# A change to a kernel

A Trainium2 kernel in raw Bass. Each change is traced through the code before it is run; then its result is given, and at the end why.

## The inputs

From the reference program:

~~~python
D_MODEL = 2048
BATCH = 1
SEQ = 256
DEPTH = 2
BLOCK_Q = 128
RMS_EPS = 1e-6
ROPE_THETA = 10000.0
MASK_VALUE = -1e30
DA_HEADS = 8
DA_QK_DIM = 128
DA_V_DIM = 2 * DA_QK_DIM
DA_WIDTH = DA_HEADS * DA_V_DIM
LAMBDA_STD = 0.1
SB_HEADS = 16
SB_HEAD_DIM = 128
SB_WIDTH = SB_HEADS * SB_HEAD_DIM
SEGMENT_SIZES = (
    2 * DA_HEADS * DA_QK_DIM,
    2 * DA_HEADS * DA_QK_DIM,
    DA_WIDTH,
    DA_WIDTH,
    SB_WIDTH,
    SB_WIDTH,
    SB_WIDTH,
    SB_WIDTH,
    D_MODEL,
    D_MODEL,
)
IN_COLS = sum(SEGMENT_SIZES)
N_META = 16
D_MIX = D_MODEL
CONV_W = D_MIX // 4
CONV_K = 31
HEAD_DIM = 64
N_HEADS = (D_MIX // 2) // HEAD_DIM
N_KV = 4
GROUP = N_HEADS // N_KV
ATT_W = N_HEADS * HEAD_DIM
KV_W = N_KV * HEAD_DIM
WINDOW = 128
BLOCK = 128
ROT_DIM = HEAD_DIM // 4
ROPE_THETA_2 = 500000.0
LRU_W = D_MIX // 4
LRU_HEADS = 8
LRU_HEAD_DIM = LRU_W // LRU_HEADS
LRU_CONV_K = 4
LRU_C = 8.0
IN_TOTAL = sum(IN_WIDTHS)
OUT_IN = CONV_W + ATT_W + LRU_W
LN_EPS = 1e-5
def setup_inputs(seed=0):
    out = dict(first_inputs(seed))
    for name, value in second_inputs(seed + 1).items():
        if name != "x":
            out[name + "_2"] = value
    return out
def setup_inputs(seed=0):
    import zlib
    import numpy as np
    out = dict(_drawn_inputs(seed))
    spreads = {}
    factors = {'norm_gain': 3.489,
     'qk_q_gain': 8.0,
     'qk_k_gain': 8.0,
     'lambda_k2': 7.725,
     'subln_gain': 8.0,
     'ln_in_g_2': 2.858,
     'conv_dw_b_2': 8.0,
     'conv_ln_g_2': 52.799,
     'conv_ln_b_2': 51.985,
     'conv_pw_b_2': 38.121,
     'attn_sinks_2': 45.672,
     'lru_conv_b_2': 8.0,
     'lru_ba_2': 200.0,
     'lru_bx_2': 64.0,
     'ln_in_b_2': 4.047}
    for name, (base, spread) in spreads.items():
        noise = np.random.default_rng([zlib.crc32(name.encode()), seed]).standard_normal(out[name].shape)
        drawn = base * np.exp(spread * noise) if base else spread * noise
        out[name] = __import__('jax').numpy.asarray(drawn.astype(out[name].dtype))
    for name, factor in factors.items():
        out[name] = (out[name] * factor).astype(out[name].dtype)
    return out
~~~

## The kernel

This version passes the check below. Parts that the changes do not touch are left out, as marked.

~~~python
from contextlib import ExitStack
import itertools
import math
import numpy as np
import concourse.bass as bass
from concourse import mybir
F32 = mybir.dt.float32
F32R = mybir.dt.float32r
ACT = mybir.ActivationFunctionType
ALU = mybir.AluOpType
AX = mybir.AxisListType
P = 128
DEPTH = 2
D = 2048
SEQ = 256
KC = D // P
NT = SEQ // P
HALF = 1024
RING = 4
HALVES = D * 512 // P // HALF
HEADS = 16
# ... lines 22 to 32 stand in the diff
R_COLS = R_SUBLN + 2 * P
META = 16
TOK = META + SEQ
# ... lines 36 to 42 left out
HALVES2 = HALVES * UNITS2
KEY, VAL, QUERY, CVAL, CGLU, RX, RGATE, AGATE, CGATE = 0, 2, 4, 12, 16, 20, 24, 28, 36
# ... lines 45 to 50 left out
FIRST = 6
FIRST_HALVES = FIRST * KC // 8
# ... lines 53 to 60 left out
E_MASK = E_SIN + TOK
# ... lines 62 to 105 left out
        self.at = 16512
    def place(self, name, shape, dt=F32, at=None):
        size = -(-4 * int(np.prod(shape[1:])) // 64) * 64
        offset = self.at if at is None else at
        if at is None:
            self.at += size
        return self.nc.alloc_sbuf_tensor_at(name, list(shape), dt, offset=offset)
    def psum(self, name, shape):
        return self.ctx.enter_context(self.nc.psum_tensor(name, list(shape), F32))
    def sem(self, name):
        return self.ctx.enter_context(self.nc.semaphore(name))
    def sems(self, name, n):
        return [self.sem(f"{name}{i}") for i in range(n)]
def build_program(nc, weights, x_in, consts1, params1, kept1, rope1, meta_in, ln_in, consts2, params2,
                  mats2, rows2, out):
    with ExitStack() as ctx:
        mem = Memory(nc, ctx)
        sem, sems = mem.sem, mem.sems
        raw = mem.place("raw", [P, RING, HALF])
# ... lines 125 to 127 left out
        work = mem.psum("work", [P, 4, 512])
        raw_loaded = sems("raw_loaded", RING)
        hi_ready = sem("hi_ready")
        split_ready = sem("split_ready")
# ... lines 132 to 135 left out
        hT = [mem.place(f"hT_{s}", [P, KC, SEQ], F32R) for s in ("hi", "lo")]
# ... lines 137 to 139 left out
        cst = mem.place("cst", [P, C_COLS])
        ropeC = mem.place("ropeC", [P, NT, 2, P])
        ropeS = mem.place("ropeS", [P, NT, 2, P])
        small = mem.place("small", [P, 96])
        kept = mem.place("kept", [P, DEPTH, KC + 2])
        rows_at = mem.at
# ... lines 146 to 152 stand in the diff
        TZ = mem.place("TZ", [P, NT, 256])
# ... lines 154 to 167 stand in the diff
        half_neg = small[:, 1:17]
        ssx, rstdx, half_rstdx = small[:, 20:22], small[:, 22:24], small[:, 76:78]
        lam_dot, lam_exp, neg_lam = small[:, 24:26], small[:, 26:28], small[:, 28:29]
        qk_ss, qk_rstd = small[:, 32:40], small[:, 40:48]
        neg_max, psums, precip = small[:, 48:52], small[:, 52:56], small[:, 56:60]
# ... lines 173 to 196 stand in the diff
        yT_turned, yT_hi, yT_lo, x_added = sem("yT_turned"), sem("yT_hi"), sem("yT_lo"), sem("x_added")
        mem.at = stack_base + 4 * NT * D
        F = mem.place("F", [P, KC, TOK])
        pj_at = mem.at
        PJ = mem.place("PJ", [P, 40, TOK])
# ... lines 202 to 204 left out
        mem.at = h2_at
        h2 = [mem.place(f"h2_{s}", [P, KC, TOK + 2], F32R) for s in ("hi", "lo")]
        LNT = mem.place("LNT", [P, 4, TOK])
# ... lines 208 to 217 left out
        IG = mem.place("IG", [P, 4, TOK])
# ... lines 219 to 225 left out
        mem.at = stack_base
# ... lines 227 to 263 left out
        pw_ready, pw_gated, y2_hi, y2_lo = sem("pw_ready"), sem("pw_gated"), sem("y2_hi"), sem("y2_lo")
        post_fsum, post_mean, post_shift, post_center, post_alpha, post_sq = (
            sem(n) for n in ("post_fsum", "post_mean", "post_shift", "post_center", "post_alpha", "post_sq"))
# ... lines 267 to 273 stand in the diff
            k = max(j, FROM[l])
# ... lines 275 to 297 left out
        def masking(l, c):
            parts = len(score_parts(l))
# ... lines 300 to 307 left out
        n_halves = weights.shape[0]
        def kind_of(l, i, kind):
# ... lines 310 to 321 stand in the diff
            return UNITS1 * m["l"] + step_units + (0 if this else 2)
        @block.sync
        def _(sp):
# ... lines 325 to 329 left out
            sp.dma_start(kept[:, :, :], kept1).then_inc(set_loaded, 16)
            for slot in range(RING):
                sp.dma_start(raw[:, slot, :], weights[slot]).then_inc(raw_loaded[slot], 16)
# ... lines 333 to 343 stand in the diff
            sp.wait_ge(out_stored, 8 * 16)
        @block.gpsimd
        def _(pool):
# ... lines 347 to 353 left out
            def rsqrt_mean(out_, sums, tmp, count, var_sem, value, rs_sem):
                scale(tmp, sums, 1.0 / count, RMS_EPS, ALU.mult, ALU.add).then_inc(var_sem, 1)
                pool.wait_ge(var_sem, value)
                pool.tensor_tensor(out_, tmp, half_neg[:, 0:tmp.shape[1]], ALU.pow).then_inc(rs_sem, 1)
            def layer_start(l):
# ... lines 359 to 369 left out
                scale(subln[:, :], par[:, R_SUBLN:R_SUBLN + 256], kept[:, l, KC + 1:KC + 2], None,
                                   ALU.mult).then_inc(tables_ready, 1)
                pool.wait_ge(x_ss, 2 * (l + 1))
# ... lines 373 to 391 stand in the diff
                pool.tensor_tensor(QN[:, :, :, :], QN[:, :, :, :], SQ[:, :, :, :], ALU.add).then_inc(rotating, 1)
                pool.wait_ge(rotating, 8 * m["k"] + 8)
                pool.wait_ge(qk_rs, m["k"] + 1)
                r = qk_rstd.rearrange("p (t a) -> p t a", t=NT).unsqueeze(3).to_broadcast([P, NT, 4, P])
                pool.tensor_tensor(QN[:, :, :, :], QN[:, :, :, :], r, ALU.mult).then_inc(qn_ready, 1)
            def silu_z(m):
# ... lines 398 to 401 left out
                if m["kind"] == "DA":
# ... lines 403 to 405 left out
                    pool.tensor_tensor(ZG[:, :, :], ZG[:, :, :], g, ALU.mult).then_inc(z_ready, 1)
                else:
                    pool.tensor_tensor(ZG[:, :, :], ZG[:, :, :], z, ALU.mult).then_inc(z_ready, 1)
# ... lines 409 to 421 stand in the diff
                with pool.Fori(0, 4) as j:
# ... lines 423 to 489 left out
        def _(act):
            def split(u, a, b):
                for s in range(a, b):
                    unit, slot, again = u + s // HALVES, s % RING, s % HALVES // RING
                    act.wait_ge(raw_loaded[slot], 16 * (2 * unit + again + 1))
                    if slot < RING - 1:
                        act.wait_ge(split_free[slot], 2 * unit + again)
                    elif again:
                        act.wait_ge(split_free[slot], unit + 1)
                    else:
                        act.wait_ge(acc_ready, unit)
                    act.activation(w_hi[:, slot, :], raw[:, slot, :], ACT.Copy).then_inc(hi_ready, 1)
            def split2(n):
                use, slot = HALVES * U2 + n, n % RING
# ... lines 504 to 518 left out
            def layer_start(l):
# ... lines 520 to 526 stand in the diff
                    h_hi(l, 0)
                    act.activation(w_hi[:, 0, 512:HALF], raw[:, 0, 512:HALF], ACT.Copy).then_inc(hi_ready, 1)
# ... lines 529 to 536 left out
            def first_step(m):
                l = m["l"]
                u = UNITS1 * l
                split(u, 8, 10)
                act.wait_ge(x_added, 4 * l)
                for t in range(NT):
                    act.activation(rows[:, t, :], X[:, t, :], ACT.Square, accum_out=ssx[:, t:t + 1]).then_inc(x_ss, 1)
                split(u, 10, 12)
# ... lines 545 to 555 stand in the diff
                act.wait_ge(acc_ready, u + 1)
                for t in range(NT):
                    ins = act.activation(VZ[:, t, :, :].rearrange("p a n -> p (a n)"), acc[:, 2 + t, :], ACT.Copy,
                                         scale=rstdx[:, t:t + 1])
                ins.then_inc(vz_evac, 1)
                act.wait_ge(vz_evac, m["n"] + 1)
                act.activation(TZ[:, :, :], VZ[:, :, 1, :], ACT.Tanh, scale=0.5).then_inc(z_tanh, 1)
            def evac_qk(m):
                u = first_unit(m, None)
                act.wait_ge(acc_ready, u + 1)
                for t in range(NT):
                    ins = act.activation(QK[:, t, :, :].rearrange("p a n -> p (a n)"), acc[:, t, :], ACT.Copy,
# ... lines 568 to 579 stand in the diff
                    for t, (lo, hi) in enumerate(((0, 256), (256, 384))):
                        c = 2 * t + a
                        act.activation(SM[:, a, lo:hi], SM[:, a, lo:hi], ACT.Exp, bias=neg_max[:, c:c + 1],
                                       accum_out=psums[:, c:c + 1]).then_inc(probs, 1)
# ... lines 584 to 640 stand in the diff
                for t in range(NT):
                    ins = act.activation(gate[b][:, t, :], acc[:, 2 * b + t, :], ACT.Tanh, scale=half_rstdx[:, t:t + 1])
                ins.then_inc(gate_tanh, 1)
# ... lines 644 to 654 left out
            for l in range(DEPTH):
                layer_start(l)
                layer_steps(act, l, first_step, step)
# ... lines 658 to 664 stand in the diff
                gates(l, 3)
# ... lines 666 to 946 left out
        def _(dve):
            def split(u, a, b):
                for s in range(a, b):
                    use = HALVES * u + s
                    dve.wait_ge(hi_ready, use + 1)
                    dve.tensor_tensor(w_lo[:, s % RING, :], raw[:, s % RING, :], w_hi[:, s % RING, :], ALU.subtract)\
                        .then_inc(split_ready, 1)
# ... lines 954 to 979 left out
            def first_step(m):
# ... lines 981 to 984 left out
                for a in range(2):
# ... lines 986 to 999 stand in the diff
                dve.tensor_reduce(qk_ss.rearrange("p (t a) -> p t a", t=NT), SQ[:, :, :, :], AX.X, ALU.add).then_inc(qk_sum, 1)
            def mask_scores(m):
                k = m["k"]
                dve.wait_ge(scored, m["n"] + 1)
                mask = cst[:, C_DAMASK:C_DAMASK + 384].unsqueeze(1).to_broadcast([P, 2, 384])
# ... lines 1005 to 1008 left out
            def mix_maps(m):
# ... lines 1010 to 1023 left out
            def copy_aT(m):
                dve.wait_ge(aT_turned, m["k"] + 1)
                dve.tensor_copy(AT[:, :], work[:, 0, 0:384]).then_inc(aT_copied, 1)
            def softplus(m):
# ... lines 1028 to 1084 stand in the diff
                y = rows[:, :, bass.ds(512 * j, 512)]
# ... lines 1086 to 1108 left out
            for l in range(DEPTH):
# ... lines 1110 to 1116 stand in the diff
                    gates(l, j)
# ... lines 1118 to 1618 left out
        def _(pe):
# ... lines 1620 to 1634 left out
            def halves(u, stat, a, b, parts=None, early=False):
                for s in range(a, b):
                    if parts is not None:
                        sem_, before = parts
                        pe.wait_ge(sem_, before + s + 1)
                    product(u + s // HALVES, stat, s % HALVES, s // HALVES, early)
# ... lines 1641 to 1652 left out
            def first_step(m):
                l = m["l"]
                u = UNITS1 * l
# ... lines 1656 to 1662 stand in the diff
                pe.wait_ge(qk_evac, m["n"])
# ... lines 1664 to 1670 left out
                if l == 0:
# ... lines 1672 to 1714 stand in the diff
                    pe.wait_ge(aT_copied, m["k"] + 1)
                    v = [VZ[:, t, 0, :] for t in range(NT)]
                    pe.matmul(work[:, 1, 0:256], AT[:, 256:384], v[0], start=True, stop=True)
# ... lines 1718 to 1762 stand in the diff
                halves(u, uaT, 0, 8)
# ... lines 1764 to 2072 left out
            for l in range(DEPTH):
# ... lines 2074 to 2098 left out
                for k in range(11, UNITS2):
                    for s in range(HALVES):
                        T = 4 * (k - 10) + s // 2
# ... lines 2102 to 2118 left out
def stack1_weights(w_in, w_a, w_b, w_out):
    cols, gates = stack1_columns()
    parts = [halves_of(w_in, cols)]
# ... lines 2122 to 2126 left out
    return parts
def stack1_consts():
# ... lines 2129 to 2143 stand in the diff
    inv = np.exp(-(np.arange(0, P, 2, dtype=np.float32) / np.float32(P)) * np.float32(math.log(10000.0)), dtype=np.float32)
    ang = (np.arange(SEQ, dtype=np.float32)[:, None] * inv[None, :]).astype(np.float32)
# ... lines 2146 to 2148 left out
    scale = np.array([P ** -0.5, 1.0], np.float32)
# ... lines 2150 to 2175 left out
    at = np.cumsum([0, conv, conv, conv, att, kv, kv, att, lru, lru])
# ... lines 2177 to 2186 left out
    first = w_in[:, cols[:FIRST].reshape(-1)].reshape(KC, P, FIRST, P).transpose(0, 2, 1, 3)
    first = first.reshape(FIRST_HALVES, 8, P, P).transpose(0, 2, 1, 3).reshape(FIRST_HALVES, P, HALF)
# ... lines 2189 to 2223 left out
    for at, w in ((M_WA, a["lru_wa_2"][l]), (M_WX, a["lru_wx_2"][l])):
# ... lines 2225 to 2234 left out
    weights = []
# ... lines 2236 to 2257 left out
        args.append(nc.dram_tensor(name, value.shape, mybir.dt.from_np(value.dtype), kind="ExternalInput").ap())
# ... lines 2259 to 2262 left out
~~~

## The check

Each version is built for the chip and then run in the instruction-level simulator with its race detector on. The run must end, and the outputs must be finite and agree with the reference within bounds. A version can fail by a data race, a semaphore race, a deadlock, NaN or inf, wrong values, a read of memory that it has not written, or a refusal by the build. The simulator fills memory that was never written with NaN and refuses most reads of bytes that still belong to an earlier tile.

## Change 1, to the kernel above

~~~diff
--- before.py
+++ after.py
@@ -22,11 +22,11 @@
 UNITS1 = 2 * HEADS + 16 + 4
 RMS_EPS = 1e-6
 MASK = -1e30
-C_ID, C_NEGTRI, C_NEGONE = 0, P, 2 * P
-C_DAMASK = 3 * P
-C_SBKEEP = 6 * P
-C_SBMASK = 9 * P
-C_COLS = 12 * P
+C_ID = 0
+C_DAMASK = P
+C_SBKEEP = 4 * P
+C_SBMASK = 7 * P
+C_COLS = 10 * P
 R_QK = 0
 R_LAM = R_QK + 4 * P
 R_SUBLN = R_LAM + 4 * P
@@ -146,7 +146,9 @@
         QK = mem.place("QK", [P, NT, 4, P])
         QT = mem.place("QT", [P, 4, SEQ])
         VZ = mem.place("VZ", [P, NT, 2, 256])
+        sm_at = mem.at
         SM = mem.place("SM", [P, 2, 384])
+        UB = mem.place("UB", [P, 4, 4, 32], at=sm_at)
         MX = mem.place("MX", [P, 2, 384])
         rows = mem.place("rows", [P, NT, D], at=rows_at)
         pair_at = mem.at
@@ -154,14 +156,20 @@
         ZG = mem.place("ZG", [P, NT, 256])
         yB = mem.place("yB", [P, NT, 512], at=pair_at)
         AT = mem.place("AT", [P, 384])
-        U = mem.place("U", [P, NT, 256])
+        u_at = mem.at
+        U = mem.place("U", [P, 2, NT, P])
+        UT = mem.place("UT", [P, 4, 4, 32], at=u_at)
         qn_at = mem.at
         QN = mem.place("QN", [P, NT, 4, P])
         sq_at = mem.at
         SQ = mem.place("SQ", [P, NT, 4, P])
+        QB = mem.place("QB", [P, 4, 8, 32], at=sq_at)
+        QL = mem.place("QL", [P, 4, 8, 32], at=qn_at)
+        qk_moved = nc.dram_tensor("qk_moved", (4, 32, 4, 256), F32).ap()
+        u_moved = nc.dram_tensor("u_moved", (4, 32, 4, P), F32).ap()
         gate = [mem.place("gate_a", [P, NT, 512], at=qn_at), mem.place("gate_b", [P, NT, 512], at=sq_at)]
-        sm_hi = mem.place("sm_hi", [P, 2, 384], F32R, at=qn_at)
-        sm_lo = mem.place("sm_lo", [P, 2, 384], F32R, at=sq_at)
+        WT = mem.place("WT", [P, 2, 384], at=sq_at)
+        CU = mem.place("CU", [P, 2, 384], at=qn_at)
         par = mem.place("par", [P, R_COLS], at=qn_at)
         assert rows_at + 16 * 1024 <= pair_at and mem.at <= 229368, mem.at
         ident = cst[:, C_ID:C_ID + P]
@@ -173,24 +181,25 @@
         o_ss, o_rstd = small[:, 60:62], small[:, 62:64]
         x_tmp, qk_tmp, o_tmp = small[:, 64:66], small[:, 66:74], small[:, 74:76]
         subln = mem.place("subln", [P, 256])
-        tri = mem.place("tri", [P, 2 * P], F32R)
         assert mem.at <= 229376, mem.at
         x_loaded = sems("x_loaded", 8)
         set_loaded, cst_loaded, par_loaded = sem("set_loaded"), sem("cst_loaded"), sem("par_loaded")
         first_hi, first_lo = sem("first_hi"), sem("first_lo")
         const_set, scale_due = sem("const_set"), sem("scale_due")
-        tables_ready, lam_dots, lam_exps, lam_ready = sem("tables_ready"), sem("lam_dots"), sem("lam_exps"), sem("lam_ready")
+        tables_ready, lam_steps = sem("tables_ready"), sem("lam_steps")
         x_ss, x_rstd = sem("x_ss"), sem("x_rstd")
         hT_turned, hT_hi, hT_lo = sem("hT_turned"), sem("hT_hi"), sem("hT_lo")
         qk_evac, qk_sq, qk_sum, rotating, qk_rs, qn_ready = (
             sem(n) for n in ("qk_evac", "qk_sq", "qk_sum", "rotating", "qk_rs", "qn_ready"))
-        qkT_turned, qkT_copied, scored = sem("qkT_turned"), sem("qkT_copied"), sem("scored")
+        qk_blocks, qk_stored, qk_loaded, qkT_copied, scored = (
+            sem(n) for n in ("qk_blocks", "qk_stored", "qk_loaded", "qkT_copied", "scored"))
         maxed, probs, mixing, mixed, aT_turned, aT_copied = (
             sem(n) for n in ("maxed", "probs", "mixing", "mixed", "aT_turned", "aT_copied"))
-        sp_steps, sp_ln, sp_sum, sp_hi, sp_ready, cumulated, w_arg, w_ready = (
-            sem(n) for n in ("sp_steps", "sp_ln", "sp_sum", "sp_hi", "sp_ready", "cumulated", "w_arg", "w_ready"))
+        sp_steps, sp_ln, sp_sum, w_turned, wT_copied, w_arg, w_ready = (
+            sem(n) for n in ("sp_steps", "sp_ln", "sp_sum", "w_turned", "wT_copied", "w_arg", "w_ready"))
         av_ready, o_sq, head_steps, o_rs, u_ready = (sem(n) for n in ("av_ready", "o_sq", "head_steps", "o_rs", "u_ready"))
-        uT_turned, uT_hi, uT_lo = sem("uT_turned"), sem("uT_hi"), sem("uT_lo")
+        u_blocks, u_stored, uT_loaded, uT_hi, uT_lo = (
+            sem("u_blocks"), sem("u_stored"), sem("uT_loaded"), sem("uT_hi"), sem("uT_lo"))
         vz_evac, z_tanh, z_half, z_ready = (sem(n) for n in ("vz_evac", "z_tanh", "z_half", "z_ready"))
         gate_tanh, gate_ready, ya_ready, yb_ready, y_ready = (
             sem(n) for n in ("gate_tanh", "gate_ready", "ya_ready", "yb_ready", "y_ready"))
@@ -267,7 +276,7 @@
         post_delta, post_ss, post_var, post_sub, post_mul = (
             sem(n) for n in ("post_delta", "post_ss", "post_var", "post_sub", "post_mul"))
         norm_root, norm_rs, post_sqsum = sem("norm_root"), sem("norm_rs"), sem("post_sqsum")
-        out_copied, out_copied2, out_stored = sem("out_copied"), sem("out_copied2"), sem("out_stored")
+        out_copied2, out_stored = sem("out_copied2"), sem("out_stored")
         def conv_tap(eng, l, ch, j):
             x, o = PJ[:, CVAL + ch, :], PJ[:, CGLU + ch, :]
             w = R2_DW + CONV_K * ch + CONV_K - 1 - j
@@ -310,12 +319,22 @@
             return {"kind": kind, "l": l, "i": i, "k": 8 * l + i, "n": HEADS * l + i + (0 if kind == "DA" else 8)}
         def layer_steps(eng, l, first, step):
             first(kind_of(l, 0, "DA"))
-            with eng.Fori(1, 8) as i:
-                step(kind_of(l, i, "DA"), kind_of(l, i - 1, "DA"))
-            step(kind_of(l, 0, "SB"), kind_of(l, 7, "DA"))
-            with eng.Fori(1, 8) as i:
-                step(kind_of(l, i, "SB"), kind_of(l, i - 1, "SB"))
-            step(None, kind_of(l, 7, "SB"))
+            step(kind_of(l, 1, "DA"), kind_of(l, 0, "DA"), None)
+            with eng.Fori(2, 8) as i:
+                step(kind_of(l, i, "DA"), kind_of(l, i - 1, "DA"), kind_of(l, i - 2, "DA"))
+            step(kind_of(l, 0, "SB"), kind_of(l, 7, "DA"), kind_of(l, 6, "DA"))
+            step(kind_of(l, 1, "SB"), kind_of(l, 0, "SB"), kind_of(l, 7, "DA"))
+            with eng.Fori(2, 8) as i:
+                step(kind_of(l, i, "SB"), kind_of(l, i - 1, "SB"), kind_of(l, i - 2, "SB"))
+            step(None, kind_of(l, 7, "SB"), kind_of(l, 6, "SB"))
+        def store_qk(eng, m):
+            eng.wait_ge(qk_blocks, m["n"] + 1)
+            eng.dma_start(qk_moved.rearrange("i c j n -> (i c) j n"), QB[:, :, :, :].rearrange("p j b r -> p j (b r)")).then_inc(qk_stored, 16)
+        def load_qk(eng, m):
+            eng.wait_ge(qk_stored, 16 * (m["n"] + 1))
+            for j in range(4):
+                eng.dma_start(QL[32 * j:32 * j + 32, :, :, :].rearrange("p i b r -> p i (b r)"),
+                              qk_moved[:, :, j, :].rearrange("i c n -> c i n")).then_inc(qk_loaded, 16)
         def first_unit(this, prev):
             m = this or prev
             step_units = 2 * m["i"] + (0 if m["kind"] == "DA" else 16)
@@ -333,11 +352,53 @@
                 x_part(slot + 1)
             for f in range(RING + 1, 8):
                 x_part(f)
-            with sp.Fori(1, n_halves // RING) as r:
-                for slot in range(RING):
-                    sp.wait_ge(split_ready, RING * r + (slot + 1 - RING))
-                    sp.dma_start(raw[:, slot, :], weights[bass.ds(RING * r + slot, 1), :, :].rearrange("a p n -> p (a n)"))\
+            def loads(first, a, b):
+                for h in range(a, b):
+                    slot = h % RING
+                    sp.wait_ge(split_ready, first + (h + 1 - RING))
+                    sp.dma_start(raw[:, slot, :], weights[bass.ds(first + h, 1), :, :].rearrange("a p n -> p (a n)"))\
                       .then_inc(raw_loaded[slot], 16)
+            def store_u(m):
+                sp.wait_ge(u_blocks, m["n"] + 1)
+                sp.dma_start(u_moved.rearrange("i c j n -> (i c) j n"), UB[:, :, :, :].rearrange("p j b r -> p j (b r)")).then_inc(u_stored, 16)
+            def load_uT(m):
+                sp.wait_ge(u_stored, 16 * (m["n"] + 1))
+                for j in range(4):
+                    sp.dma_start(UT[32 * j:32 * j + 32, :, :, :].rearrange("p i b r -> p i (b r)"),
+                                 u_moved[:, :, j, :].rearrange("i c n -> c i n")).then_inc(uT_loaded, 16)
+            def first_step(m):
+                first = HALVES * UNITS1 * m["l"]
+                loads(first, RING, 16 + RING)
+            def step(this, prev, done):
+                first = HALVES * first_unit(this, prev)
+                late = 1 if prev["kind"] == "SB" else 0
+                if late:
+                    loads(first, 4, 8)
+                else:
+                    loads(first, 4, 6)
+                    store_qk(sp, prev)
+                    loads(first, 6, 8)
+                    load_qk(sp, prev)
+                    loads(first, 8, 10)
+                if done:
+                    load_uT(done)
+                loads(first, 8 if late else 10, 16)
+                if this and this["kind"] == "SB":
+                    store_qk(sp, this)
+                loads(first, 16, 18)
+                store_u(prev)
+                loads(first, 18, 20)
+                if this and this["kind"] == "SB":
+                    load_qk(sp, this)
+            for l in range(DEPTH):
+                layer_steps(sp, l, first_step, step)
+                first = HALVES * (UNITS1 * l + 2 * HEADS + 2) + RING
+                loads(first, 0, RING)
+                load_uT(kind_of(l, 7, "SB"))
+                rest = HALVES * UNITS1 * (l + 1) + (RING if l + 1 < DEPTH else HALVES2 * DEPTH) - first
+                assert rest % RING == 0
+                with sp.Fori(1, rest // RING) as r:
+                    loads(RING * r + first, 0, RING)
             for n, (t, j) in enumerate(OUT_ORDER):
                 sp.wait_ge(out_copied2, n + 1)
                 sp.dma_start(out[t * P:t * P + P, columns_of(j)], out_rows[:, t, columns_of(j)]).then_inc(out_stored, 16)
@@ -373,19 +434,24 @@
                 rsqrt_mean(rstdx, ssx, x_tmp, D, tables_ready, 6 * (l + 1), x_rstd)
                 pool.wait_ge(x_rstd, 2 * l + 1)
                 scale(half_rstdx, rstdx, 0.5, None, ALU.mult).then_inc(x_rstd, 1)
-            def rotate(m):
+            def rotate(m, before=None):
                 pool.wait_ge(qk_evac, m["n"] + 1)
                 pool.tensor_tensor(SQ[:, :, :, :], QK[:, :, :, :], QK[:, :, :, :], ALU.mult).then_inc(qk_sq, 1)
-                pool.wait_ge(qk_sum, m["k"] + 1)
-                rsqrt_mean(qk_rstd, qk_ss, qk_tmp, P, rotating, 8 * m["k"] + 1, qk_rs)
+                if not before:
+                    pool.wait_ge(lam_steps, 4 * m["l"] + 2)
                 q4 = [QK[:, t, :, :].rearrange("p (a m) d -> p a m d", a=2) for t in range(NT)]
                 s4 = [SQ[:, t, :, :].rearrange("p (a m) d -> p a m d", a=2) for t in range(NT)]
                 n4 = [QN[:, t, :, :].rearrange("p (a m) d -> p a m d", a=2) for t in range(NT)]
                 for t in range(NT):
                     c = ropeC[:, t, :, :].unsqueeze(2).to_broadcast([P, 2, 2, P])
+                    pool.tensor_tensor(n4[t], q4[t], c, ALU.mult).then_inc(rotating, 1)
+                pool.wait_ge(qk_sum, m["k"] + 1)
+                rsqrt_mean(qk_rstd, qk_ss, qk_tmp, P, rotating, 8 * m["k"] + 3, qk_rs)
+                if before:
+                    head_norm(before)
+                for t in range(NT):
                     s = ropeS[:, t, :, :].unsqueeze(2).to_broadcast([P, 2, 2, P])
                     H = P // 2
-                    pool.tensor_tensor(n4[t], q4[t], c, ALU.mult).then_inc(rotating, 1)
                     pool.tensor_tensor(s4[t][:, :, :, 0:H], q4[t][:, :, :, H:P], s[:, :, :, 0:H], ALU.mult).then_inc(rotating, 1)
                     pool.tensor_tensor(s4[t][:, :, :, H:P], q4[t][:, :, :, 0:H], s[:, :, :, H:P], ALU.mult).then_inc(rotating, 1)
                 pool.wait_ge(rotating, 8 * m["k"] + 7)
@@ -409,13 +475,12 @@
             def head_norm(m):
                 pool.wait_ge(o_sq, 2 * (m["k"] + 1))
                 rsqrt_mean(o_rstd, o_ss, o_tmp, 256, head_steps, 2 * m["k"] + 2, o_rs)
-            def step(this, prev):
-                if prev:
-                    silu_z(prev)
-                    if prev["kind"] == "DA":
-                        head_norm(prev)
+            def step(this, prev, done):
+                silu_z(prev)
                 if this and this["kind"] == "DA":
-                    rotate(this)
+                    rotate(this, prev)
+                elif prev["kind"] == "DA":
+                    head_norm(prev)
             for l in range(DEPTH):
                 layer_start(l)
                 layer_steps(pool, l, rotate, step)
@@ -520,7 +585,7 @@
                 u = UNITS1 * l
                 if l == 0:
                     act.wait_ge(const_set, 2)
-                    act.activation(small[:, 90:91], U[:, 0, 0:1], ACT.Copy)
+                    act.activation(small[:, 90:91], U[:, 0, 0, 0:1], ACT.Copy)
                     act.wait_ge(set_loaded, 32)
                     act.wait_ge(raw_loaded[0], 16)
                     act.activation(w_hi[:, 0, 0:512], raw[:, 0, 0:512], ACT.Copy).then_inc(first_hi, 1)
@@ -545,11 +610,8 @@
                 act.wait_ge(x_rstd, 2 * l + 2)
                 evac_qk(m)
                 split(u, 12, 14)
-                act.wait_ge(lam_dots, 2 * (l + 1))
-                act.activation(lam_exp, lam_dot, ACT.Exp).then_inc(lam_exps, 1)
-                if l == 0:
-                    act.wait_ge(cst_loaded, 16)
-                    act.activation(tri[:, :], cst[:, C_NEGTRI:C_NEGTRI + 2 * P], ACT.Copy)
+                act.wait_ge(lam_steps, 4 * l + 2)
+                act.activation(lam_exp, lam_dot, ACT.Exp).then_inc(lam_steps, 1)
                 split(u, 14, 16)
             def evac_vz(m):
                 u = first_unit(m, None) + 1
@@ -568,12 +630,11 @@
                                          scale=rstdx[:, t:t + 1])
                 ins.then_inc(qk_evac, 1)
             def copy_qkT(m):
-                act.wait_ge(qkT_turned, m["n"] + 1)
-                scale = 1.0 if m["kind"] == "DA" else P ** -0.5
-                act.activation(QT[:, 0:2, :], work[:, 0, :].rearrange("p (a n) -> p a n", a=2), ACT.Copy, scale=scale)\
-                    .then_inc(qkT_copied, 1)
-                act.activation(QT[:, 2:4, :], work[:, 1, :].rearrange("p (a n) -> p a n", a=2), ACT.Copy)\
-                    .then_inc(qkT_copied, 1)
+                act.wait_ge(qk_loaded, 64 * (m["n"] + 1))
+                for a, scale in ((0, 1.0 if m["kind"] == "DA" else P ** -0.5), (2, 1.0)):
+                    act.activation(QT[:, a:a + 2, :].rearrange("p a (t i r) -> p (a t) i r", t=NT, i=4),
+                                   QL[:, :, 2 * a:2 * a + 4, :].rearrange("p i b r -> p b i r"), ACT.Copy, scale=scale)\
+                        .then_inc(qkT_copied, 1)
             def softmax(m):
                 act.wait_ge(maxed, 2 * (m["k"] + 1))
                 for a in range(2):
@@ -584,57 +645,62 @@
             def softplus(m):
                 k = m["k"]
                 act.wait_ge(scored, m["n"] + 1)
+                act.wait_ge(u_stored, 16 * m["n"])
                 act.activation(SM[:, :, :], work[:, 2:4, 0:384], ACT.Abs).then_inc(sp_steps, 1)
                 act.wait_ge(sp_steps, 2 * k + 1)
                 act.activation(SM[:, :, :], SM[:, :, :], ACT.Exp, scale=-1.0).then_inc(sp_steps, 1)
                 act.wait_ge(sp_steps, 2 * k + 2)
                 act.activation(SM[:, :, :], SM[:, :, :], ACT.Ln, bias=1.0).then_inc(sp_ln, 1)
-            def softplus_hi(m):
-                act.wait_ge(sp_sum, 2 * m["k"] + 2)
-                act.activation(sm_hi[:, :, :], SM[:, :, :], ACT.Copy).then_inc(sp_hi, 1)
             def stick_weights(m):
                 act.wait_ge(w_arg, m["k"] + 1)
                 act.activation(MX[:, :, :], MX[:, :, :], ACT.Exp).then_inc(w_ready, 1)
+            def copy_wT(m):
+                act.wait_ge(w_turned, m["k"] + 1)
+                act.activation(WT[:, :, :], work[:, 2:4, 0:384], ACT.Copy).then_inc(wT_copied, 1)
             def square_o(m):
                 act.wait_ge(av_ready, m["n"] + 1)
                 for t in range(NT):
                     act.activation(SM[:, t, 0:256], work[:, 1, 256 * t:256 * t + 256], ACT.Square,
                                    accum_out=o_ss[:, t:t + 1]).then_inc(o_sq, 1)
             def u_hi(m):
-                act.wait_ge(uT_turned, m["n"] + 1)
+                act.wait_ge(uT_loaded, 64 * (m["n"] + 1))
                 dst = (uaT if m["kind"] == "DA" else ubT)[0]
-                act.activation(dst[:, bass.ds(2 * m["i"], 2), :], work[:, 0, :].rearrange("p (c n) -> p c n", c=2), ACT.Copy)\
-                    .then_inc(uT_hi, 1)
-            def step(this, prev):
+                act.activation(dst[:, bass.ds(2 * m["i"], 2), :].rearrange("p c (t i r) -> p (c t) i r", t=NT, i=4),
+                               UT[:, :, :, :].rearrange("p i b r -> p b i r"), ACT.Copy).then_inc(uT_hi, 1)
+            def step(this, prev, done):
                 u = first_unit(this, prev)
-                if prev:
-                    split(u, 0, 4)
-                    evac_vz(prev)
+                split(u, 0, 4)
+                evac_vz(prev)
                 split(u, 4, 5)
-                if prev:
+                if prev["kind"] == "DA":
+                    split(u, 5, 8)
                     copy_qkT(prev)
-                split(u, 5, 7)
-                if prev:
-                    (softmax if prev["kind"] == "DA" else softplus)(prev)
-                split(u, 7, 8)
-                if prev and prev["kind"] == "SB":
-                    softplus_hi(prev)
-                late = prev and prev["kind"] == "SB"
-                split(u, 8, 11)
-                if late:
+                    split(u, 8, 9)
+                    if done:
+                        u_hi(done)
+                    split(u, 9, 10)
+                    softmax(prev)
+                    split(u, 10, 11)
+                    evac_qk(this)
+                    split(u, 11, 14)
+                    square_o(prev)
+                    split(u, 14, 16)
+                else:
+                    copy_qkT(prev)
+                    split(u, 5, 7)
+                    softplus(prev)
+                    split(u, 7, 9)
+                    u_hi(done)
+                    split(u, 9, 10)
                     stick_weights(prev)
-                split(u, 11, 12)
-                if this:
-                    evac_qk(this)
-                else:
-                    evac_gate(prev["l"], 0, 0)
-                if prev and prev["kind"] == "DA":
-                    square_o(prev)
-                split(u, 12, 16 if late else 15)
-                if prev:
-                    u_hi(prev)
-                if not late:
-                    split(u, 15, 16)
+                    split(u, 10, 11)
+                    copy_wT(prev)
+                    split(u, 11, 12)
+                    if this:
+                        evac_qk(this)
+                    else:
+                        evac_gate(prev["l"], 0, 0)
+                    split(u, 12, 16)
             def evac_gate(l, j, b):
                 act.wait_ge(acc_ready, UNITS1 * l + 2 * HEADS + 4 * j + b + 1)
                 act.wait_ge((ya_ready, yb_ready)[b], 4 * l + j)
@@ -658,7 +724,9 @@
                 g0 = UNITS1 * l + 2 * HEADS
                 split(g0 + 2, 0, 4)
                 evac_gate(l, 0, 1)
-                split(g0 + 2, 4, 16)
+                split(g0 + 2, 4, 6)
+                u_hi(kind_of(l, 7, "SB"))
+                split(g0 + 2, 6, 16)
                 with act.Fori(1, 3) as j:
                     gates(l, j)
                     split(g0 + 4 * j + 2, 4, 16)
@@ -986,14 +1054,14 @@
                     q = par[:, R_LAM + 2 * P * a:R_LAM + 2 * P * a + P]
                     k = par[:, R_LAM + 2 * P * a + P:R_LAM + 2 * P * (a + 1)]
                     dve.tensor_tensor_reduce(AT[:, P * a:P * a + P], q, k, 1.0, 0.0, ALU.mult, ALU.add,
-                                             lam_dot[:, a:a + 1]).then_inc(lam_dots, 1)
+                                             lam_dot[:, a:a + 1]).then_inc(lam_steps, 1)
                 split(u, 11, 12)
                 qk_sums(m)
                 split(u, 12, 15)
-                dve.wait_ge(lam_exps, l + 1)
+                dve.wait_ge(lam_steps, 4 * l + 3)
                 dve.tensor_scalar(neg_lam, lam_exp[:, 1:2], lam_exp[:, 0:1], kept[:, l, KC:KC + 1],
-                                  ALU.subtract, ALU.subtract).then_inc(lam_ready, 1)
-                dve.wait_ge(lam_ready, l + 1)
+                                  ALU.subtract, ALU.subtract).then_inc(lam_steps, 1)
+                dve.wait_ge(lam_steps, 4 * l + 4)
                 split(u, 15, 16)
             def qk_sums(m):
                 dve.wait_ge(qk_sq, m["k"] + 1)
@@ -1028,57 +1096,88 @@
                 k = m["k"]
                 dve.wait_ge(sp_ln, k + 1)
                 dve.scalar_tensor_tensor(SM[:, :, :], work[:, 2:4, 0:384], 0.0, SM[:, :, :], ALU.max, ALU.add).then_inc(sp_sum, 1)
-                dve.wait_ge(sp_sum, 2 * k + 1)
-                keep = cst[:, C_SBKEEP:C_SBKEEP + 384].unsqueeze(1).to_broadcast([P, 2, 384])
-                dve.tensor_tensor(SM[:, :, :], SM[:, :, :], keep, ALU.mult).then_inc(sp_sum, 1)
-            def softplus_lo(m):
-                dve.wait_ge(sp_hi, m["k"] + 1)
-                dve.tensor_tensor(sm_lo[:, :, :], SM[:, :, :], sm_hi[:, :, :], ALU.subtract).then_inc(sp_ready, 1)
+            def sums_after(m):
+                k = m["k"]
+                dve.wait_ge(sp_sum, 4 * k + 1)
+                keep = cst[:, C_SBKEEP:C_SBKEEP + 384]
+                for a in range(2):
+                    dve.tensor_tensor_scan(CU[:, a, ::-1], SM[:, a, ::-1], keep[:, ::-1], 0.0, ALU.add, ALU.mult).then_inc(sp_sum, 1)
             def stick_args(m):
-                dve.wait_ge(cumulated, m["k"] + 1)
+                k = m["k"]
+                dve.wait_ge(sp_sum, 4 * k + 3)
+                dve.scalar_tensor_tensor(MX[:, :, :], work[:, 2:4, 0:384], 0.0, CU[:, :, :], ALU.add, ALU.subtract).then_inc(sp_sum, 1)
+                dve.wait_ge(sp_sum, 4 * k + 4)
                 mask = cst[:, C_SBMASK:C_SBMASK + 384].unsqueeze(1).to_broadcast([P, 2, 384])
-                dve.scalar_tensor_tensor(MX[:, :, :], work[:, 2:4, 0:384], 0.0, mask, ALU.min, ALU.add).then_inc(w_arg, 1)
+                dve.scalar_tensor_tensor(MX[:, :, :], MX[:, :, :], 0.0, mask, ALU.min, ALU.add).then_inc(w_arg, 1)
             def make_u(m):
                 dve.wait_ge(z_ready, m["n"] + 1)
+                dve.wait_ge(uT_lo, m["n"])
                 if m["kind"] == "DA":
                     dve.wait_ge(o_rs, m["k"] + 1)
                     for t in range(NT):
-                        dve.scalar_tensor_tensor(U[:, t, :], work[:, 1, 256 * t:256 * t + 256], o_rstd[:, t:t + 1],
-                                                 ZG[:, t, :], ALU.mult, ALU.mult).then_inc(u_ready, 1)
+                        dve.scalar_tensor_tensor(U[:, :, t, :], work[:, 1, 256 * t:256 * t + 256].rearrange("p (c n) -> p c n", c=2),
+                                                 o_rstd[:, t:t + 1], ZG[:, t, :].rearrange("p (c n) -> p c n", c=2),
+                                                 ALU.mult, ALU.mult).then_inc(u_ready, 1)
                 else:
                     dve.wait_ge(av_ready, m["n"] + 1)
-                    dve.tensor_tensor(U[:, :, :], work[:, 1, :].rearrange("p (t n) -> p t n", t=2), ZG[:, :, :], ALU.mult)\
-                        .then_inc(u_ready, 2)
+                    for t in range(NT):
+                        dve.tensor_tensor(U[:, :, t, :], work[:, 1, 256 * t:256 * t + 256].rearrange("p (c n) -> p c n", c=2),
+                                          ZG[:, t, :].rearrange("p (c n) -> p c n", c=2), ALU.mult).then_inc(u_ready, 1)
+                dve.wait_ge(u_ready, 2 * (m["n"] + 1))
+                dve.transpose(UB[:, :, :, :].rearrange("p j b r -> p b j r"),
+                              U[:, :, :, :].rearrange("p c t (j n) -> p (c t) j n", j=4)).then_inc(u_blocks, 1)
+            def turn_qk(m):
+                if m["kind"] == "DA":
+                    dve.wait_ge(qn_ready, m["k"] + 1)
+                else:
+                    dve.wait_ge(qk_evac, m["n"] + 1)
+                src = QN if m["kind"] == "DA" else QK
+                dve.transpose(QB[:, :, :, :].rearrange("p j (a t) r -> p a t j r", a=4),
+                              src[:, :, :, :].rearrange("p t a (j n) -> p a t j n", j=4)).then_inc(qk_blocks, 1)
             def u_lo(m):
                 dve.wait_ge(uT_hi, m["n"] + 1)
                 hi, lo = uaT if m["kind"] == "DA" else ubT
                 c = bass.ds(2 * m["i"], 2)
-                dve.tensor_tensor(lo[:, c, :], work[:, 0, :].rearrange("p (c n) -> p c n", c=2), hi[:, c, :], ALU.subtract)\
-                    .then_inc(uT_lo, 1)
-            def step(this, prev):
+                tokens = "p c (t i r) -> p (c t) i r"
+                dve.tensor_tensor(lo[:, c, :].rearrange(tokens, t=NT, i=4), UT[:, :, :, :].rearrange("p i b r -> p b i r"),
+                                  hi[:, c, :].rearrange(tokens, t=NT, i=4), ALU.subtract).then_inc(uT_lo, 1)
+            def step(this, prev, done):
                 u = first_unit(this, prev)
-                split(u, 0 if prev else RING, 6)
-                if prev and prev["kind"] == "DA":
+                late = 1 if prev["kind"] == "SB" else 0
+                if late:
+                    split(u, 0, 7)
+                    softplus(prev)
+                    sums_after(prev)
+                    split(u, 7, 9)
+                    stick_args(prev)
+                    split(u, 9, 11)
+                    u_lo(done)
+                    split(u, 11, 12)
+                    if this:
+                        turn_qk(this)
+                    split(u, 12, 14)
+                    make_u(prev)
+                    split(u, 14, 16)
+                else:
+                    split(u, 0, 3)
+                    turn_qk(prev)
+                    split(u, 3, 9)
                     mask_scores(prev)
-                late = 1 if prev and prev["kind"] == "SB" else 0
-                split(u, 6, 8)
-                if prev:
-                    (softplus if late else mix_maps)(prev)
-                if late:
-                    split(u, 8, 9)
-                    softplus_lo(prev)
-                split(u, 8 + late, 10 + late)
-                if prev:
-                    (stick_args if late else copy_aT)(prev)
-                split(u, 10 + late, 12)
-                if this and this["kind"] == "DA":
-                    qk_sums(this)
-                split(u, 12, 13 + late)
-                if prev:
+                    split(u, 9, 10)
+                    if done:
+                        u_lo(done)
+                    split(u, 10, 11)
+                    mix_maps(prev)
+                    split(u, 11, 12)
+                    copy_aT(prev)
+                    if this["kind"] == "DA":
+                        qk_sums(this)
+                    split(u, 12, 13)
+                    if this["kind"] == "SB":
+                        turn_qk(this)
+                    split(u, 13, 15)
                     make_u(prev)
-                split(u, 13 + late, 16)
-                if prev:
-                    u_lo(prev)
+                    split(u, 15, 16)
             def branch(l, j, b):
                 dve.wait_ge(acc_ready, UNITS1 * l + 2 * HEADS + 4 * j + 2 + b + 1)
                 dve.wait_ge(gate_ready, 8 * l + 2 * j + b + 1)
@@ -1110,7 +1209,9 @@
                 layer_start(l)
                 layer_steps(dve, l, first_step, step)
                 g0 = UNITS1 * l + 2 * HEADS
-                split(g0 + 2, 0, 12)
+                split(g0 + 2, 0, 7)
+                u_lo(kind_of(l, 7, "SB"))
+                split(g0 + 2, 7, 12)
                 branch(l, 0, 0)
                 split(g0 + 2, 12, 16)
                 with dve.Fori(1, 3) as j:
@@ -1656,7 +1757,7 @@
                 if l == 0:
                     pe.wait_ge(const_set, 2)
                     for _ in range(FIRST_WARM):
-                        pe.matmul(work[:, 3, 0:256], U[:, 0, 0:P], U[:, 1, :], start=True, stop=True)
+                        pe.matmul(work[:, 3, 0:256], U[:, 0, 0, :], U[:, 1, :, :], start=True, stop=True)
                     pe.wait_ge(set_loaded, 32)
                     turn_h(l, 0)
                     turn_h(l, 1)
@@ -1672,43 +1773,24 @@
                     pe.wait_ge(cst_loaded, 16)
                 pe.wait_ge(vz_evac, m["n"])
                 halves(u, hT, 8, 16)
-            def turn_qk(m):
-                if m["kind"] == "DA":
-                    pe.wait_ge(qn_ready, m["k"] + 1)
-                src = QN if m["kind"] == "DA" else QK
-                pe.wait_ge(uT_lo, m["n"])
-                for a in range(4):
-                    for t in range(NT):
-                        o = a % 2 * SEQ + t * P
-                        ins = pe.transpose(work[:, a // 2, o:o + P], src[:, t, a, :], ident)
-                ins.then_inc(qkT_turned, 1)
             def scores(m):
                 pe.wait_ge(qkT_copied, 2 * (m["n"] + 1))
                 for a in range(2):
                     q, k = QT[:, a, :], QT[:, 2 + a, :]
-                    if m["kind"] == "DA":
-                        pe.matmul(work[:, 2 + a, 0:256], q[:, P:256], k, start=True, stop=True, skip_group_check=True)
-                        ins = pe.matmul(work[:, 2 + a, 256:384], q[:, 0:P], k[:, 0:P], start=False, stop=True, skip_group_check=True)
-                    else:
-                        pe.matmul(work[:, 2 + a, 0:256], k[:, 0:P], q, start=True, stop=True, skip_group_check=True)
-                        ins = pe.matmul(work[:, 2 + a, 256:384], k[:, P:256], q[:, P:256], start=False, stop=True,
-                                        skip_group_check=True)
+                    pe.matmul(work[:, 2 + a, 0:256], q[:, P:256], k, start=True, stop=True, skip_group_check=True)
+                    ins = pe.matmul(work[:, 2 + a, 256:384], q[:, 0:P], k[:, 0:P], start=False, stop=True, skip_group_check=True)
                 ins.then_inc(scored, 1)
             def turn_a(m):
                 pe.wait_ge(mixed, 2 * (m["k"] + 1))
                 for b in range(3):
                     ins = pe.transpose(work[:, 0, b * P:b * P + P], MX[:, 0, b * P:b * P + P], ident)
                 ins.then_inc(aT_turned, 1)
-            def cumulate(m):
-                pe.wait_ge(sp_ready, m["k"] + 1)
+            def turn_w(m):
+                pe.wait_ge(w_ready, m["k"] + 1)
                 for a in range(2):
-                    for part in (sm_hi, sm_lo):
-                        pe.matmul(work[:, 2 + a, 0:384], tri[:, 0:P], part[:, a, :], start=False, stop=True,
-                                  skip_group_check=True)
-                    for part in (sm_hi, sm_lo):
-                        ins = pe.matmul(work[:, 2 + a, P:256], tri[:, P:2 * P], part[:, a, 256:384], start=False,
-                                        stop=True, skip_group_check=True)
-                ins.then_inc(cumulated, 1)
+                    for b in range(3):
+                        ins = pe.transpose(work[:, 2 + a, b * P:b * P + P], MX[:, a, b * P:b * P + P], ident)
+                ins.then_inc(w_turned, 1)
             def values(m):
                 pe.wait_ge(vz_evac, m["n"] + 1)
                 if m["kind"] == "DA":
@@ -1718,45 +1800,39 @@
                     pe.matmul(work[:, 1, 256:512], AT[:, 0:P], v[0], start=True, stop=False)
                     pe.matmul(work[:, 1, 256:512], AT[:, P:256], v[1], start=False, stop=True).then_inc(av_ready, 1)
                 else:
-                    pe.wait_ge(w_ready, m["k"] + 1)
+                    pe.wait_ge(wT_copied, m["k"] + 1)
                     for a in range(2):
                         v = [VZ[:, t, 0, a * P:a * P + P] for t in range(NT)]
                         o = a * P
-                        pe.matmul(work[:, 1, o:o + P], MX[:, a, 0:P], v[0], start=True, stop=True)
-                        pe.matmul(work[:, 1, 256 + o:256 + o + P], MX[:, a, P:256], v[0], start=True, stop=False)
-                        ins = pe.matmul(work[:, 1, 256 + o:256 + o + P], MX[:, a, 256:384], v[1], start=False, stop=True)
+                        pe.matmul(work[:, 1, o:o + P], WT[:, a, 256:384], v[0], start=True, stop=True)
+                        pe.matmul(work[:, 1, 256 + o:256 + o + P], WT[:, a, 0:P], v[0], start=True, stop=False)
+                        ins = pe.matmul(work[:, 1, 256 + o:256 + o + P], WT[:, a, P:256], v[1], start=False, stop=True)
                     ins.then_inc(av_ready, 1)
-            def turn_u(m):
-                pe.wait_ge(u_ready, 2 * (m["n"] + 1))
-                for c in range(2):
-                    for t in range(NT):
-                        o = c * SEQ + t * P
-                        ins = pe.transpose(work[:, 0, o:o + P], U[:, t, c * P:c * P + P], ident)
-                ins.then_inc(uT_turned, 1)
-            def step(this, prev):
+            def step(this, prev, done):
                 u = first_unit(this, prev)
                 m = this or prev
                 pe.wait_ge(qk_evac, this["n"] if this else prev["n"] + 1)
-                parts = None if prev else (hT_lo, 8 * this["l"])
-                halves(u, hT, 0, 1, parts)
-                if prev:
-                    turn_qk(prev)
-                halves(u, hT, 1, 3, parts)
-                if prev:
+                late = prev["kind"] == "SB"
+                vz_free = this["n"] if this else prev["n"] + 1
+                if late:
+                    halves(u, hT, 0, 3)
                     scores(prev)
-                late = 1 if prev and prev["kind"] == "SB" else 0
-                halves(u, hT, 3, 7 + late, parts)
-                if prev:
-                    (cumulate if late else turn_a)(prev)
-                halves(u, hT, 7 + late, 8, parts)
-                pe.wait_ge(vz_evac, this["n"] if this else prev["n"] + 1)
-                halves(u, hT, 8, 9 + late)
-                if prev:
+                    halves(u, hT, 3, 8)
+                    pe.wait_ge(vz_evac, vz_free)
+                    turn_w(prev)
+                    halves(u, hT, 8, 10)
                     values(prev)
-                halves(u, hT, 9 + late, 13 + late)
-                if prev:
-                    turn_u(prev)
-                halves(u, hT, 13 + late, 16)
+                    halves(u, hT, 10, 16)
+                else:
+                    halves(u, hT, 0, 6)
+                    scores(prev)
+                    halves(u, hT, 6, 8)
+                    pe.wait_ge(vz_evac, vz_free)
+                    halves(u, hT, 8, 10)
+                    turn_a(prev)
+                    halves(u, hT, 10, 11)
+                    values(prev)
+                    halves(u, hT, 11, 16)
             def branches(l, j):
                 u = UNITS1 * l + 2 * HEADS + 4 * j + 2
                 pe.wait_ge(gate_tanh, 8 * l + 2 * j + 1)
@@ -2129,15 +2205,13 @@
     i = np.arange(P)
     c = np.zeros((P, C_COLS), np.float32)
     c[:, C_ID:C_ID + P] = np.eye(P)
-    c[:, C_NEGTRI:C_NEGTRI + P] = -(i[:, None] >= i[None, :]).astype(np.float32)
-    c[:, C_NEGONE:C_NEGONE + P] = -1.0
     causal = np.where(i[None, :] <= i[:, None], 0.0, MASK)
     c[:, C_DAMASK + P:C_DAMASK + 2 * P] = causal
     c[:, C_DAMASK + 2 * P:C_DAMASK + 3 * P] = causal
-    keep = (i[:, None] < i[None, :]).astype(np.float32)
+    keep = (i[None, :] < i[:, None]).astype(np.float32)
     for at, (full, diag) in ((C_SBKEEP, (1.0, keep)), (C_SBMASK, (0.0, np.where(keep > 0, 0.0, MASK)))):
-        c[:, at:at + P] = diag
-        c[:, at + P:at + 2 * P] = full
+        c[:, at:at + P] = full
+        c[:, at + P:at + 2 * P] = diag
         c[:, at + 2 * P:at + 3 * P] = diag
     return c
 def stack1_rope():
~~~

### Trace

1. Hunks in order.
- Constants: the triangle tables go and `C_COLS` becomes 10P. Mask columns move.
- Memory: `UB` lies on `SM`, `UT` on `U`, `QB` and `WT` on `SQ` (sq_at), and `QL` and `CU` on `QN` (qn_at). Two DRAM scratch tensors are new.
- Semaphores: `qk_blocks/qk_stored/qk_loaded`, `u_blocks/u_stored/uT_loaded`, `w_turned/wT_copied` and `lam_steps` are new.
- `layer_steps`: a third argument `done` and a peeled second step.
- SP: weight loads interleaved with the stores and loads of head data.
- Pool: `rotate` reordered, with `head_norm(before)` inside it.
- ACT: `copy_qkT` reads `QL`, `copy_wT` is new, `u_hi` reads `UT`.
- DVE: scan `sums_after`, `turn_qk`, and a transpose in `make_u`.
- PE: transposes of QK and U removed, `turn_w` added, SB scores take the DA orientation.
- Host: constants rewritten.

2. Sizes of aliases. `SM` is 2*384*4 = 3072 bytes and `UB` is 4*4*32*4 = 2048 bytes. `QB` and `QL` are 4*8*32*4 = 4096 bytes, as are `SQ` and `QN`. `WT` and `CU` are 3072 bytes. `UT` is 2048 bytes, as is `U`. `tri` (1024 bytes) and 2P constant columns (1024 bytes) are dropped, so space shrinks.

3. Could the first load and store counts be off? `store_qk` waits `qk_blocks >= n+1`, and each head adds one. `load_qk` waits 16(n+1), and four DMAs add 64 per head, matching `qk_loaded, 64*(n+1)`. Head 0: 1, 16, 64. Head 9: 10, 160, 640. The last, n = 31, gives 32, 512, 2048. Head u data counts the same way. These agree.

4. Is `lam_steps` consistent? Per layer there are two dots, one exp and one subtract. The waits 4l+2, 4l+3 and 4l+4 fit layers 0 and 1. In `rotate` without `before`, the wait 4l+2 also protects `par`, which shares qn_at with `QN`. It closes.

5. Does the new rotation count hold? Two products with `c` give 2, the scaling in `rsqrt_mean` gives 3, and the wait is 8k+3. Four sine products give 7, which the wait 8k+7 needs, and the sum gives 8. It holds.

6. Do the SP loads deadlock? In a DA step, `loads(first, 4, 6)` needs split_ready +1 and +2. `store_qk(prev)` needs `turn_qk` after DVE split 3, and load 7 needs +4. `store_u(prev)` stands after half 17, which needs +14. DVE reaches 14 in an SB step and 15 in a DA step before `make_u`. Loads 18 and 19 need +15 and +16, after `make_u`. No cycle shows.

7. Is the scan the right sum? Row i holds query, columns hold keys. CU is scanned backwards as (state + SM)*keep, so a column with keep 0 resets the state. For the second query tile, columns 0:256 are full then diagonal; for the first, 256:384 is diagonal. The reset at column 383 starts that block, and column 255, with keep 0, starts the other. The argument is score minus CU, clipped and masked. `WT` slices 256:384, 0:P and P:256 match tiles (0,0), (0,1) and (1,1). The values agree.

8. Are the U buffers safe? `make_u` waits `uT_lo >= n`, which comes after `uT_hi`, the load and the store of the previous head. So `U` over `UT`, `UB` rewriting and reuse of `u_moved` are covered.

9. Is `SM` safe from the outstanding read of `UB`? `softplus` has `act.wait_ge(u_stored, 16 * m["n"])`. DA `mask_scores` gains no such wait: its omitted lines are unchanged and the semaphore is new. In step (2,1,0) DVE runs it after half 8, while ACT's `u_hi(done)` comes after half 8. Hence head 0's store completion is not waited for on that path. The omitted lines presumably write `SM`, since `softmax` then updates it in place. The Trainium skill (DMA page) says the final completion of a later descriptor on one queue and engine does imply that earlier reads finished, so `load_qk` may cover this physically. It stays a suspicion, without deciding the verdict.

10. Is `QB` safe over `WT`? Take the SB step with prev = SB0, this = SB1. Writer: DVE `turn_qk(this)`, after `split(u, 11, 12)` and `dve.wait_ge(qk_evac, m["n"] + 1)`, transposes into `QB` at sq_at. Reader: PE `values(prev)` reads `WT[:, a, ...]`, also at sq_at, after `wait_ge(wT_copied, ...)` and after `halves(u, hT, 8, 10)`. What makes DVE follow PE?

11. `evac_qk(this)` waits `acc_ready >= u+1`, the unit of halves 0 to 7. It follows `copy_wT(prev)` on ACT, which implies that `turn_w` finished, and nothing later on PE. `split(u, 11, 12)` on DVE waits hi_ready 12. ACT half 11 is slot 3, unit u+1, again 0, so its wait is `acc_ready >= u+1` again. ACT half 10 is slot 2 and needs only `split_free[2] >= 2(u+1)`, that is half 6. Half 9 needs half 5. So PE may still have halves 8 and 9 and `values` ahead.

12. Is there another guard? `av_ready` is the semaphore of `values`, and DVE waits for it only in `make_u(prev)`, after `turn_qk(this)` and `split(u, 12, 14)`. SP and Pool take no `av_ready` wait on the shown path to `qk_evac`. The transpose covers 4096 bytes, hence all of `WT`. PE's read and DVE's write are thus unordered. The same holds in the looped SB steps i = 2..7 and in both layers.

13. Remaining uses of these regions. `CU` under `QL`: `stick_args(prev)` precedes `turn_qk(this)` on DVE, and the load follows qk_blocks and the store. DA `QB` over `SQ`: `evac_qk` follows `copy_qkT`, which needed the load and so the finished store. Both close.

14. The forecast is a race between `turn_qk(this)` writing `QB` and `values(prev)` reading `WT`. It exists in every SB step that has a next head, whatever the timing. Stale or overwritten weights would be only its consequence. The DA `SM` place would be the same class, earlier. No build fault or deadlock was found ahead of it.

Verdict before the run: it fails with a data race (chance of passing: 10 in 100).

### Result

The version failed with a data race.

~~~text
RaceCondition: Single-core race (core 0)
WRITE(QB_79) without proper synchronization with prior op READ(WT_83) which is PE instruction #1977, but this WRITE is only synchronized with PE instructions through #1952.
Prior Instruction I-10699 :  PE Matmult wait:S[wT_copied]>=1 out=[dt.float32@work_set+512:[[2048, 128], [1, 128]]] in=[dt.float32@VZ_66_set:[[1024, 128], [1, 128]], dt.float32@WT_83_set+256:[[768, 128], [1, 128]]] start_tensor_calc=True stop_tensor_calc=True tile_size=(128, 128) tile_position=(0, 0) 
Current Instruction I-6013 : DVE StreamTranspose wait:S[qk_evac]>=10 out=[dt.float32@QB_79_set:[[1024, 128], [32, 8], [256, 4], [1, 32]]] in=[dt.float32@QK_64_set:[[1024, 128], [128, 4], [512, 2], [1, 128]]]  update:S[qk_blocks]++1
~~~

## Trying a fix

Steps 10 to 12 found it: `qk_evac`>=10 is head 9's QB_79 write, ordered only through PE #1952; `wT_copied`>=1 is head 8's WT_83 read, #1977. `turn_qk` needs `av_ready`; step 9's `mask_scores` likely lacks `u_stored` likewise. Waits in both functions cover every loop and layer.

~~~diff
--- before.py
+++ after.py
@@ -1069,4 +1069,5 @@
             def mask_scores(m):
                 k = m["k"]
+                dve.wait_ge(u_stored, 16 * m["n"])
                 dve.wait_ge(scored, m["n"] + 1)
                 mask = cst[:, C_DAMASK:C_DAMASK + 384].unsqueeze(1).to_broadcast([P, 2, 384])
@@ -1132,4 +1133,5 @@
                 else:
                     dve.wait_ge(qk_evac, m["n"] + 1)
+                    dve.wait_ge(av_ready, m["n"])
                 src = QN if m["kind"] == "DA" else QK
                 dve.transpose(QB[:, :, :, :].rearrange("p j (a t) r -> p a t j r", a=4),
~~~

`av_ready` >= 9 puts head 9's transpose after every `WT` read of head 8. PE reaches `values` with DVE parts through half 9 only, and DVE has already split half 11, so no cycle arises. The `u_stored` count was issued in the preceding step, and the next increment needs a later `make_u`. The added waits allocate nothing. A hidden fault in omitted lines, layer 1 or the numerical comparison remains the main risk. Chance of passing: 77 in 100.

The patched version passed the check.

The pass confirms that the reported pair is ordered; it tests neither hunk alone, and the patched version was not run on a chip. `av_ready` cures it, giving up turning Q/K before `values`. The `u_stored` wait, a guess at left-out lines, adds more order than needed: `qk_stored` already implies those reads ended. "The `u_stored` count was issued in the preceding step" fails for head 16: layer 0's gates lie between. "PE reaches `values` with DVE parts through half 9 only" fails in the steps into heads 8 and 24, where the DA branch of PE also takes half 10 first; DVE has split half 11 there too, so no cycle arises. In those two steps the `av_ready` wait guards no `WT` read, since the head before is a DA head.

## Why change 1 failed

The rule is the Trainium skill's, on its overview page: the engines run in parallel, and unsynchronised access to the same memory is a real hazard. The wait for `qk_evac`, which on ACT follows `copy_wT`, orders DVE after `turn_w`, an earlier product of PE, and not after `values`.

Before the change `values` read `MX`, whose next writer, `stick_args`, waited for `cumulated` of the next head, a later product of PE.

A chip is exposed too: if DVE gets ahead, PE multiplies by turned Q/K blocks instead of weights.

The trace in hindsight. The forecast was right. Steps 10 to 12 decided it.

Step 6 is false in "Loads 18 and 19 need +15 and +16, after `make_u`": in a DA step `split(u, 13, 15)` reaches +15 before `make_u`, so of the two counts only load 19's comes after it. No deadlock results.

Step 9 rests on left-out lines of `mask_scores` ("presumably write `SM`"). The patched version adds a wait there, so its pass does not show whether one was needed. By the DMA page's read-completion rule it was not: both stores have 128 as outer dimension and use the same 16 engines on one queue, and `qk_stored` is waited for before the scores. Step 14 therefore errs in calling that place "the same class". Step 11 also rests on the left-out `product`; the message of the failing run confirms its limit.

To carry over. When a new buffer is placed over the bytes of another, take its last reader on each engine and find what orders the next writer of those bytes after that reader, directly or through other engines; a wait for an earlier product of the same engine does not cover it.
